# A change to a kernel

A Trainium2 kernel in raw Bass. Each change is traced through the code before it is run; then its result is given, and at the end why.

## The inputs

From the reference program:

~~~python
D_MODEL = 1024
BATCH = 1
SEQ = 256
DEPTH = 2
CHUNK = 64
N_MIXERS = 2
ROPE_THETA = 500000.0
EPS = 1e-6
A_HEADS = 16
A_KV_HEADS = 4
A_HEAD_DIM = 64
A_ROT = A_HEAD_DIM // 4
IDX_HEADS = 8
IDX_DIM = 64
IDX_ROT = IDX_DIM // 4
IDX_TOPK_MAX = 256
IDX_WEIGHT_SCALE = (IDX_HEADS ** -0.5) * (IDX_DIM ** -0.5)
A_QBLK = CHUNK
A_IN = A_HEADS * A_HEAD_DIM + 2 * A_KV_HEADS * A_HEAD_DIM + IDX_HEADS * IDX_DIM + IDX_DIM + IDX_HEADS
B_HEADS = 16
B_NOPE = 64
B_ROPE = 32
B_V = 64
B_Q_LORA = 384
B_KV_LORA = 256
B_QBLK = 128
B_IN = B_Q_LORA + B_KV_LORA + B_ROPE
D_FF = 4 * D_MODEL
N_A = (DEPTH + 1) // 2
N_B = DEPTH // 2
N_META = 16
POOL_WINDOWS = (2, 4, 8, 16)
N_POOL_GROUPS = len(POOL_WINDOWS)
POOL_GROUP = D_MODEL // N_POOL_GROUPS
DIFF_HEAD_DIM = 64
DIFF_HEADS = D_MODEL // (2 * DIFF_HEAD_DIM)
D_FF_2 = 256 * ((8 * D_MODEL // 3 + 255) // 256)
Q_BLOCK = 128
N_POOL_LAYERS = (DEPTH + 1) // 2
N_ATTN_LAYERS = DEPTH // 2
_drawn_inputs = setup_inputs
def setup_inputs(seed=0):
    out = dict(first_inputs(seed))
    for name, value in second_inputs(seed + 1).items():
        if name != "x":
            out[name + "_2"] = value
    return out
def setup_inputs(seed=0):
    import zlib
    import numpy as np
    out = dict(_drawn_inputs(seed))
    spreads = {}
    factors = {'b_q_norm': 8.0,
     'b_kv_norm': 8.0,
     'ffn_norm_post_2': 3.556,
     'mix_norm_post_2': 2.851,
     'attn_lambda_q1_2': 5.519,
     'attn_lambda_k1_2': 5.336,
     'attn_lambda_q2_2': 7.352,
     'attn_subln_2': 5.179}
    for name, (base, spread) in spreads.items():
        noise = np.random.default_rng([zlib.crc32(name.encode()), seed]).standard_normal(out[name].shape)
        drawn = base * np.exp(spread * noise) if base else spread * noise
        out[name] = __import__('jax').numpy.asarray(drawn.astype(out[name].dtype))
    for name, factor in factors.items():
        out[name] = (out[name] * factor).astype(out[name].dtype)
    return out
~~~

## The kernel

This version passes the check below. Parts that the changes do not touch are left out, as marked.

~~~python
from contextlib import ExitStack
import math
import numpy as np
import concourse.bass as bass
from concourse import mybir
F32 = mybir.dt.float32
F32R = mybir.dt.float32r
I32 = mybir.dt.int32
ACT = mybir.ActivationFunctionType
ALU = mybir.AluOpType
AX = mybir.AxisListType
ds = bass.ds
P = 128
D = 1024
KD = D // P
SEQ = 256
META = 16
T2 = SEQ + META
CHUNK = 64
TOPK = 64
EPS = 1e-6
THETA = 500000.0
A_HEADS, A_KV, HD = 16, 4, 64
# ... lines 24 to 28 left out
B_HEADS, B_NOPE, B_ROPE, B_V = 16, 64, 32, 64
# ... lines 30 to 33 left out
D_FF = 4 * D
KF = D_FF // P
D_FF2 = 256 * ((8 * D // 3 + 255) // 256)
KF2 = D_FF2 // P
WINDOWS = (2, 4, 8, 16)
DIFF_HEADS = 8
# ... lines 40 to 50 left out
C_RB = C_RA + P
# ... lines 52 to 57 stand in the diff
         ("b_q_norm", KQL), ("b_kv_norm", KKV), ("attn_subln_2", 1)]
GAIN = {}
_row = 0
for _name, _rows in VEC_A + VEC_B:
    GAIN[_name] = _row
# ... lines 63 to 73 left out
def constants():
# ... lines 75 to 88 left out
    key = np.arange(T2)[None]
    for i in range(2):
# ... lines 91 to 99 stand in the diff
    def __init__(self, tensor, shift):
# ... lines 101 to 107 left out
    def add(self, name, k=1):
        self.n[name] = self.n.get(name, 0) + k
        return self.n[name]
    def get(self, name):
        return self.n.get(name, 0)
# ... lines 113 to 119 left out
    def ffn(i):
        return [Gemm(f"ffn_up{i}", [KD * 256] * KF2, KF2), Gemm(f"ffn_down{i}", [KF2 * P] * KD, KD, "act_evac")]
# ... lines 122 to 135 left out
        g.c0, g.u0, g.r0 = chunk, unit, read[g.reader]
        g.before = dict(read)
# ... lines 138 to 144 left out
def two_blocks_kernel(nc, A, consts, window, out):
    G, SIZES, LANDED = plan()
    N_CHUNKS = len(SIZES)
    ctx = ExitStack()
    with ctx:
# ... lines 150 to 154 left out
        def place(name, shape, dt=F32, offset=None):
            size = 4 * int(np.prod(shape[1:]))
            if offset is None:
                offset = cursor[0]
                cursor[0] += (size + 31) // 32 * 32
                assert cursor[0] <= nc.sbuf_usable_end, name
            return nc.alloc_sbuf_tensor_at(name, shape, dt, offset=offset)
# ... lines 162 to 164 left out
        X = place("x_state", [P, KD, T2])
        XH = place("xg_high", [P, KD, T2], F32R)
# ... lines 167 to 179 stand in the diff
        rstd = place("rstd", [P, T2])
        ta = [place(f"evac_a{i}", [P, 2, T2]) for i in range(2)]
        tb = [place(f"evac_b{i}", [P, 2, T2]) for i in range(2)]
        cosA, sinA, cosB, sinB = (place(n, [P, SEQ]) for n in ("cos_a", "sin_a", "cos_b", "sin_b"))
# ... lines 184 to 186 left out
        rowinv = place("row_inverse", [P, 4, 2])
# ... lines 188 to 190 left out
        region = cursor[0]
# ... lines 192 to 195 left out
        def alias(name, shape, dt=F32):
            t = place(name, shape, dt, offset=sub[0])
            sub[0] += 4 * int(np.prod(shape[1:]))
            assert sub[0] <= region_end, name
            return t
# ... lines 201 to 203 left out
        O = alias("attn_out", [P, 2, D])
        per_layer = sub[0]
        qA = alias("a_q", [P, 8, SEQ])
        kA = alias("a_k", [P, 2, SEQ])
        vA = alias("a_v", [P, 2, KV_COLS])
        qiA = alias("a_qi", [P, 4, SEQ])
        kiA = alias("a_ki", [P, SEQ])
# ... lines 211 to 222 left out
        ssC = alias("c_square_sums", [P, 2, DIFF_HEADS])
        vaC = alias("c_variance", [P, 2, DIFF_HEADS])
        guC = alias("c_guess", [P, 2, DIFF_HEADS])
# ... lines 226 to 235 stand in the diff
        posi = alias("positions_int", [P, SEQ], I32)
        posf = alias("positions_float", [P, SEQ])
        ang = [alias(f"angle{i}", [P, SEQ]) for i in range(2)]
        turns = [alias(f"turns{i}", [P, SEQ]) for i in range(2)]
        half = [alias(f"half_sine{i}", [P, SEQ]) for i in range(2)]
        lrow = alias("lambda_rows", [P, 4, HD])
# ... lines 242 to 247 stand in the diff
        sp = [ctx.enter_context(nc.psum_tensor(f"spare{i}", [P, 2, 512], F32)) for i in range(2)]
        normps = sp[1][:, 1]
        rstd2 = place("rstd_second", [P, T2])
        names = """x_in meta_in vec_in const_in window_in pos_in lambda_in w_landed0 w_landed1 w_high w_low w_used
            dve_evac act_evac part_full ones_set ident_in gain_ready xrow_turned vec_turned x_ready xg_high
# ... lines 253 to 260 stand in the diff
        def _(sp_):
            def load_chunk(c, src, it=None, per=0, parts=None):
                if c >= 2 or it is not None:
                    sp_.wait_ge(S["w_low"], at(c - 1, it, per))
# ... lines 265 to 358 left out
        def _(pe):
            n = Counts()
            def begin(g, but=0):
                for name, value in g.before.items():
                    if value:
                        pe.wait_ge(S[name], value - (but if name == "dve_evac" else 0))
            def wait_unit(g, j, it=None, per=0):
                if j >= 2:
                    pe.wait_ge(S[g.reader], at(g.r0 + j - 1, it, per))
            def three(dst, high_w, low_w, high, low, first, last):
                pe.matmul(dst, high_w, high, start=first, stop=False)
                pe.matmul(dst, high_w, low, start=False, stop=False)
                return pe.matmul(dst, low_w, high, start=False, stop=last)
            def cols(c, a, b):
                return whi[c % 2][:, a:b], wlo[c % 2][:, a:b]
            def sum_squares(T, groups, tokens=False):
                pe.wait_ge(S["sq_read"], n.add("sq_read", groups))
                if tokens:
                    for i in range(2):
                        pe.matmul(sp[1][:, 0, i:i + 1], sqsum[:, i * P:(i + 1) * P], ones[:, 0:1],
                                  start=True, stop=True)
                pe.matmul(normps[:, 0:T], ones[:], sqsum[:, 0:T], start=True, stop=True)\
                    .then_inc(S["norm_sum"], 1)
# ... lines 382 to 391 stand in the diff
                    if between and k in between:
# ... lines 393 to 454 left out
            def ffn(i, T0, T):
                up(G[f"ffn_up{i}"], T0, T, PAIRS, KF2 // 2, *((0, 28) if i == 2 else (7, 0)))
                down(G[f"ffn_down{i}"], T, KF2, 1)
                keep_busy(sp[0][:, 0], 1)
                sum_squares(T, KD)
# ... lines 460 to 540 left out
            g = G["a_in"]
# ... lines 542 to 552 stand in the diff
                if q == 0:
                    pe.wait_ge(S["rope_done"], 3)
# ... lines 555 to 561 left out
            def key_twice(c, k, m):
                return cols(c, k * P, (k + 1) * P), P
# ... lines 564 to 575 stand in the diff
                        pe.matmul(dst, XH[:, k, t], lw, start=False, stop=False)
                        ins = pe.matmul(dst, XL[:, k, t], hw, start=False, stop=k == KD - 1)
# ... lines 578 to 610 stand in the diff
            for j in range(4):
                wide(g, j, META, SEQ, oT_waits() if j == 0 else None)
# ... lines 613 to 615 left out
            wide(g, 0, META, SEQ, xg_waits(SINGLES))
# ... lines 617 to 682 left out
            for j in range(4):
                wide(g, j, META, SEQ, oT_waits() if j == 0 else None)
            mlp(1)
# ... lines 686 to 708 stand in the diff
            g = G["qkv"]
            begin(g)
            keep_busy(sp[0][:, 0], 7)
            wide(g, 0, 0, T2, xg_waits(PAIRS))
            sum_squares(T2, 1)
            pieces = [(i, h) for i in range(2) for h in range(DIFF_HEADS)]
            before = 2 * len(pieces)
# ... lines 716 to 725 left out
            def make_scores(p):
                i, h = pieces[p]
                nk, d0 = (i + 1) * P + META, i * P + META
                if p >= 2:
                    pe.wait_ge(S["exp_done"], before + p - 1)
# ... lines 731 to 736 stand in the diff
            def prob_tiles(i):
                return [(k * P, P) for k in range(i + 1)] + [((i + 1) * P, META)]
            def turn_probs(p):
                pe.wait_ge(S["probs_ready"], p + 1)
                if p >= 2:
                    pe.wait_ge(S["pt_ready"], before + p - 1)
                for slot, (k0, nk) in enumerate(prob_tiles(pieces[p][0])):
                    ins = pe.transpose(acc[0][0:nk, p % 2, slot * P:(slot + 1) * P], Pr[p % 2][:, 0, k0:k0 + nk], ident)
                ins.then_inc(S["pt_full"], 1)
# ... lines 746 to 759 left out
            pe.wait_ge(S["dve_evac"], g.r0 + 9)
# ... lines 761 to 765 left out
            for p in range(N + 2):
# ... lines 767 to 774 stand in the diff
            keep_busy(acc[0][:, 0], 4)
            for i in range(2):
                for half in range(2):
                    pe.wait_ge(S["o_all"], 1 if i == 0 else 2 + half)
                    if i == 0:
                        pe.wait_ge(S["exp_done"], before + N)
# ... lines 781 to 799 left out
        def unit_full(g, j):
            if g.name in ("q_up", "kv_up", "pool"):
                per_chunk = g.units // len(g.sizes)
                if j % per_chunk < per_chunk - 1:
                    done = {"q_up": 0, "kv_up": 4, "pool": 8}[g.name]
                    return S["part_full"], done + j // per_chunk * (per_chunk - 1) + j % per_chunk + 1
                return S["w_used"], g.c0 + j // per_chunk + 1
            chunks = len(g.sizes) // g.units
            return S["w_used"], g.c0 + (j + 1) * chunks
        @block.scalar
        def _(act):
            n = Counts()
            def link(ins):
                ins.then_inc(S["act_step"], 1)
                act.wait_ge(S["act_step"], n.add("act_step"))
            def split(c, it=None, per=0):
                if c >= N_CHUNKS:
                    return
                act.wait_ge(S[f"w_landed{c % 2}"], at(LANDED[c], it, 8 * per))
                if c >= 2:
                    act.wait_ge(S["w_used"], at(c - 1, it, per))
                act.activation(whi[c % 2][:, 0:SIZES[c]], raw[c % 2][:, 0:SIZES[c]], ACT.Copy).then_inc(S["w_high"], 1)
# ... lines 822 to 829 left out
            def xg(gcol, T0, T, waits=(1, 1, 1, 1), high=True):
                for (a, b), k in zip(PAIRS, waits):
                    if k:
                        act.wait_ge(S["x_ready"], n.add("x_ready", k))
                    if high:
                        high_parts(a, b, gcol, T0, T, X)
                    make_squares(a, b, T0, T, D, X)
                n.add("squares")
# ... lines 838 to 1009 left out
            for rows_, table in zip(vec_rows, (VEC_A, VEC_B)):
                a = 0
                for name, k in table:
                    src = A[name]
# ... lines 1014 to 1020 left out
# ... lines 1021 to 1028 stand in the diff
                act.activation(hf[:], ang[r][:], ACT.Sin, scale=0.5).then_inc(S["half_ready"], 1)
# ... lines 1030 to 1035 left out
            act.activation(lam[:, 2:4], lam[:, 0:2], ACT.Exp).then_inc(S["lam_exp"], 1)
            g = G["a_in"]
            root(SEQ, tokens=True)
# ... lines 1039 to 1048 stand in the diff
                if q >= 2:
                    act.wait_ge(S["idx_read"], q - 1)
                nk = (q // 4 + 1) * P
                act.activation(Sm[q % 2][:, :, 0:nk], sp[1][:, :, 0:nk], ACT.Relu).then_inc(S["idx_relu"], 1)
            for j in range(3):
                rope_copy(j, j, 1 if j == 2 else 2)
                split(g.c0 + j + 2)
# ... lines 1056 to 1070 stand in the diff
            out_high()
# ... lines 1072 to 1090 left out
            attention(pieces, lambda i: (i + 1) * P, lambda i: [(0, 2 * (i + 1), P)], None)
# ... lines 1092 to 1115 stand in the diff
                                         scale=gain[:, GAIN["pool_scale_2"] + k:GAIN["pool_scale_2"] + k + 1],
# ... lines 1117 to 1126 stand in the diff
            root(T2)
# ... lines 1128 to 1139 left out
            def exps(p):
                act.wait_ge(S["s_read"], before + p + 1)
                if p >= 2:
                    act.wait_ge(S["pt_full"], before + p - 1)
                nk = (pieces[p][0] + 1) * P + META
                for c in range(2):
                    ins = act.activation(Pr[p % 2][:, c, 0:nk], sp[p % 2][:, c, 0:nk], ACT.Exp,
                                         bias=rowneg[:, p % 4, c:c + 1], accum_out=rowsum[:, p % 4, c:c + 1])
                ins.then_inc(S["exp_done"], 1)
# ... lines 1149 to 1160 stand in the diff
                act.activation(guC[:, i], guC[:, i], ACT.Exp, scale=-0.5).then_inc(S["c_guess"], 1)
            for j in range(11):
                split(g.c0 + j + 2)
                if 4 <= j < 10:
                    i, h = (j - 4) // 2, j % 2
                    nt = META if i == 2 else P
# ... lines 1167 to 1170 left out
            for p in range(N + 3):
                if p < N:
                    exps(p)
                if p == 4:
# ... lines 1175 to 1181 stand in the diff
            n.add("o_full", N)
# ... lines 1183 to 1185 left out
            sq0 = n.get("squares")
            for j in range(4):
                if j < 3:
                    split(g.c0 + j + 2)
                gc = GAIN["mix_norm_post_2"] + KD + 2 * j
# ... lines 1191 to 1202 left out
        def _(dve):
# ... lines 1204 to 1206 left out
            def link(ins):
                ins.then_inc(S["dve_step"], 1)
                dve.wait_ge(S["dve_step"], n.add("dve_step"))
            def split(c, it=None, per=0):
                if c >= N_CHUNKS:
                    return
                dve.wait_ge(S["w_high"], at(c + 1, it, per))
                s = slice(0, SIZES[c])
                dve.tensor_tensor(wlo[c % 2][:, s], raw[c % 2][:, s], whi[c % 2][:, s].bitcast(F32), ALU.subtract)\
                    .then_inc(S["w_low"], 1)
# ... lines 1217 to 1219 left out
            def across(v, tiles):
                return v.unsqueeze(1).to_broadcast([v.shape[0], tiles, v.shape[1]])
# ... lines 1222 to 1239 left out
                dve.tensor_tensor(sqsum[:, 0:T], a, b, ALU.add).then_inc(S["sq_read"], 1)
# ... lines 1241 to 1251 left out
            def xg(gcol, T0, T, then):
                for a, b in PAIRS:
                    low_parts(a, b, gcol, T0, T)
                squares_after(then, T)
# ... lines 1256 to 1258 left out
            def variance(T):
                dve.wait_ge(S["log_made"], n.add("log_made"))
                link(dve.tensor_scalar(var[:, 0:T], normps[:, 0:T], EPS, None, ALU.add))
# ... lines 1262 to 1271 stand in the diff
                                         across(r[0:rows_, 0:T], tiles), ALU.mult)
            def rope(u, rows_, tiles, cos, sin, dst, last=None):
                dve.wait_ge(S["rope_turned"], n.add("rope_turned"))
# ... lines 1275 to 1294 left out
                    dve.tensor_tensor(x, x, acc[(g.u0 + j) % 2][:, :, 0:SEQ], ALU.add).then_inc(S["dve_evac"], 1)
# ... lines 1296 to 1388 left out
                    dve.tensor_tensor(a, acc[(g.u0 + j + 1) % 2][:, :, 0:T], q, ALU.mult).then_inc(S["dve_evac"], 1)
# ... lines 1390 to 1519 left out
            link(dve.tensor_scalar(tokvar[:], sp[1][:, 0, 0:2], EPS, None, ALU.add))
# ... lines 1521 to 1540 stand in the diff
                dve.wait_ge(S["idx_relu"], q + 1)
# ... lines 1542 to 1550 left out
            def select(i, a, b):
                s = score[:, i, 0:(i + 1) * P]
                for _ in range(a, b):
                    link(dve.max(top8[:], s))
# ... lines 1555 to 1569 stand in the diff
                                        tokrstd[:, i:i + 1], IDX_SCALE, ALU.mult, ALU.mult)
# ... lines 1571 to 1601 stand in the diff
                return o[:, 2 * m * HD:(2 * m + 2) * HD].rearrange("p (c d) -> p c d", c=2)
            def four_apart(o, m):
# ... lines 1604 to 1611 stand in the diff
# ... lines 1612 to 1670 left out
            def normed(dst, gcol, T0, T, k):
                return dve.scalar_tensor_tensor(dst, X[:, k, T0:T0 + T], gain[:, gcol + k:gcol + k + 1], rstd[:, 0:T],
                                                ALU.mult, ALU.mult)
# ... lines 1674 to 1677 left out
                    n.add("x_ready")
# ... lines 1679 to 1716 stand in the diff
            post_norm(0, T2, gcol=PRE + KD)
# ... lines 1718 to 1734 left out
                dve.tensor_tensor(dst, src, across(r, 2), ALU.mult).then_inc(S["dve_evac"], 1)
# ... lines 1736 to 1762 left out
                dve.tensor_scalar(vaC[:, i], ssC[:, i], 1 / (2 * HD), EPS, ALU.mult, ALU.add).then_inc(S["c_var"], 1)
# ... lines 1764 to 1775 left out
            for p in range(1, N + 2):
# ... lines 1777 to 1780 left out
                if p >= 2:
# ... lines 1782 to 1790 stand in the diff
            n.add("s_full", N)
# ... lines 1792 to 1794 left out
            dve.wait_ge(S["c_guess"], 2)
# ... lines 1796 to 1835 left out
~~~

## The check

Each version is built for the chip and then run in the instruction-level simulator with its race detector on. The run must end, and the outputs must be finite and agree with the reference within bounds. A version can fail by a data race, a semaphore race, a deadlock, NaN or inf, wrong values, a read of memory that it has not written, or a refusal by the build. The simulator fills memory that was never written with NaN and refuses most reads of bytes that still belong to an earlier tile. The race detector takes semaphore waits and drains, with what follows from them, as order. Queue order serves between TensorE's matmuls and transposes, except in the row-tile case below; on another engine it does not order a compute instruction's write after an earlier compute instruction's read, whatever the distance. It also counts as data races, when nothing orders them, two engines on one PSUM bank and 32-partition quadrant, reads included; two matmuls from different row tiles of one tiling mode into one bank and quadrant; and two Pool instructions in which different Q7 cores both read or both write the same 16 partitions, the cores being counted from each operand's start partition. A wait on an engine's compute instruction covers its earlier compute instructions. Most reads of SBUF or PSUM bytes last written under another tensor's name are refused, padding included.

## Change 1, to the kernel above

~~~diff
--- before.py
+++ after.py
@@ -52,6 +52,8 @@
 C_CHUNK = C_RB + B_QK
 C_CAUSAL = C_CHUNK + 2 * SEQ
 C_ALL = C_CAUSAL + 2 * T2
+TOKENS = [(0, P), (P, P), (2 * P, META)]
+BAND = sum(T2 - t0 for t0, _ in TOKENS)
 VEC_A = [("attn_norm", 2 * KD), ("mlp_norm", 2 * KD), ("final_norm", KD),
          ("ffn_norm_pre_2", 4 * KD), ("ffn_norm_post_2", 4 * KD)]
 VEC_B = [("mix_norm_pre_2", 2 * KD), ("mix_norm_post_2", 2 * KD), ("pool_b_2", KD), ("pool_scale_2", KD),
@@ -91,9 +93,16 @@
         row = (i * P + np.arange(P))[:, None]
         c[:, C_CHUNK + i * SEQ:C_CHUNK + (i + 1) * SEQ] = np.where(key[:, :SEQ] < (row // CHUNK + 1) * CHUNK, 0, NEG)
         c[:, C_CAUSAL + i * T2:C_CAUSAL + (i + 1) * T2] = np.where(key <= row + META, 0, NEG)
-    t = np.arange(T2)
-    window = np.stack([1.0 / np.minimum(t + 1, w) for w in WINDOWS]).astype(np.float32)
-    return c, window
+    band = np.zeros((P, len(WINDOWS) * BAND), np.float32)
+    col = np.arange(T2)[None]
+    for g, w in enumerate(WINDOWS):
+        o = g * BAND
+        for t0, nt in TOKENS:
+            row = t0 + np.arange(nt)[:, None]
+            mean = np.where((row <= col) & (row > col - w), 1.0 / np.minimum(col + 1, w), 0.0) - (row == col)
+            band[0:nt, o:o + T2 - t0] = mean[:, t0:]
+            o += T2 - t0
+    return c, band
 def at(n, it, per):
     return n if it is None else it * per + n
 class Flat:
@@ -167,13 +176,14 @@
         XL = place("xg_low", [P, KD, T2], F32R)
         F = place("mixer_out", [P, KD, T2])
         cst = place("constants", [P, C_ALL])
-        winv = place("window_inverse", [P, len(WINDOWS), T2])
         ones = place("ones", [P, P])
         eps = place("epsilon", [P, 1])
         gain = place("gains", [P, N_VEC_A + N_VEC_B])
         squares = place("squares", [P, KD, T2])
         sq = [squares[:, 2 * i:2 * i + 2] for i in range(2)]
-        sqsum = place("square_sum", [P, T2])
+        sqsum = place("square_sum", [P, 3 * P])
+        tvar, tguess, tstep, trstd = (place(n, [P, 3]) for n in ("tokens_variance", "tokens_guess", "tokens_step",
+                                                                 "tokens_rstd"))
         var = place("variance", [P, T2])
         guess = place("rstd_guess", [P, T2])
         step = place("rstd_step", [P, T2])
@@ -226,10 +236,9 @@
         stC = alias("c_step", [P, 2, DIFF_HEADS])
         rsC = alias("c_rstd", [P, 2, DIFF_HEADS])
         sub[0] = region
-        PAD = max(WINDOWS)
-        hnP = alias("pool_in", [P, KD, PAD + T2])
-        win = [alias(f"pool_sum{i}", [P, KD, PAD + T2]) for i in range(2)]
-        dfP = alias("pool_diff", [P, KD, T2])
+        Z = alias("pool_mixed", [P, 3, D])
+        band = place("pool_band", [P, len(WINDOWS) * BAND], offset=region + 4 * KF2 * T2)
+        assert 4 * (KF2 * T2 + len(WINDOWS) * BAND) <= 4 * KF * SEQ
         sub[0] = region
         meta_rows = alias("meta_rows", [META, D])
         vec_rows = [alias("vector_rows_a", [N_VEC_A, P]), alias("vector_rows_b", [N_VEC_B, P])]
@@ -242,6 +251,7 @@
         lprod = alias("lambda_products", [P, 2, HD])
         xrows = F[:].rearrange("p k t -> p (k t)")[:, 0:2 * D].rearrange("p (i d) -> p i d", i=2)
         vF = F
+        plain = [F[:, 2 * i:2 * i + 2, 0:SEQ] for i in range(4)]
         ident = cst[:, C_ID:C_ID + P]
         rotA, rotB = cst[:, C_RA:C_RA + P], cst[0:B_QK, C_RB:C_RB + B_QK]
         acc = [ctx.enter_context(nc.psum_tensor(f"acc{i}", [P, 2, 512], F32)) for i in range(2)]
@@ -253,8 +263,9 @@
             xg_ready sq_made sq_read norm_sum log_made guess_made dve_step act_step hid_high hid_ready
             gate_silu rope_turned kr_ready kr_spread angle_ready half_ready lam_ready lam_exp v_turned
             v_ready rope_raw rope_read rope_done idx_full idx_relu idx_read s_full s_read exp_done probs_ready
-            pt_full pt_ready o_full o_read o_all o_turned oT_high oT_ready q_ready c_var c_guess pool_ready
-            y_ready y_turned y_rows out_done""".split()
+            pt_full pt_ready o_full o_read o_all o_turned oT_high oT_ready q_ready c_var c_guess pool_full
+            tok_ready z_full z_act z_dve y_kept
+                        c_squares y_ready y_turned y_rows out_done""".split()
         S = {n: sem(n) for n in names}
         block = ctx.enter_context(nc.Block())
         @block.sync
@@ -382,10 +393,13 @@
             def keep_busy(bank, times, width=512):
                 for _ in range(times):
                     pe.matmul(bank[:, 0:width], ones[:], cst[:, 0:width], start=True, stop=True)
-            def wide(g, j, T0, T, ready=None, it=None, per=0, tiles=None, M=2, between=None):
+            def wide(g, j, T0, T, ready=None, it=None, per=0, tiles=None, M=2, between=None, free=None):
                 c, u = g.c0 + j, g.u0 + j
                 pe.wait_ge(S["w_low"], at(c + 1, it, per))
-                wait_unit(g, j, it, per)
+                if free:
+                    pe.wait_ge(*free)
+                else:
+                    wait_unit(g, j, it, per)
                 for k in range(KD):
                     if ready is not None and ready[k] is not None:
                         pe.wait_ge(*ready[k])
@@ -542,11 +556,15 @@
             pe.wait_ge(S["const_in"], 16)
             pe.wait_ge(S["ones_set"], 1)
             keep_busy(sp[0][:, 1], 6)
-            def turn_raw(r, u, tiles):
+            def turn_raw(r, tiles):
                 pe.wait_ge(S["rope_raw"], r + 1)
-                if r >= 2:
-                    pe.wait_ge(S["rope_read"], r - 1)
-                pe.matmul(sp[0][:, r % 2, 0:tiles * SEQ], rotA, ta[r % 2][:, 0:tiles, 0:SEQ], start=True, stop=True)\
+                if r == 7:
+                    bank = acc[1][:, 1]
+                else:
+                    bank = sp[0][:, r % 2]
+                    if r >= 2:
+                        pe.wait_ge(S["rope_read"], r - 1)
+                pe.matmul(bank[:, 0:tiles * SEQ], rotA, plain[r % 4][:, 0:tiles], start=True, stop=True)\
                     .then_inc(S["rope_turned"], 1)
             def index_logits(q):
                 i, m = q // 4, q % 4
@@ -564,12 +582,14 @@
             def values_by_token(j):
                 c, u, wide_ = g.c0 + j, g.u0 + j, KV_COLS + IDX_HEADS
                 pe.wait_ge(S["w_low"], c + 1)
-                wait_unit(g, j)
+                pe.wait_ge(S["rope_raw"], 2)
                 for i in range(2):
                     t = slice(META + i * P, META + (i + 1) * P)
                     for k in range(KD):
                         if i == 0 and k == 4:
-                            turn_raw(2, 2, 1)
+                            turn_raw(2, 1)
+                        if i == 1 and k == 6:
+                            index_logits(0)
                         hw, lw = cols(c, k * wide_, (k + 1) * wide_)
                         dst = acc[u % 2][:, i, 0:wide_]
                         pe.matmul(dst, XH[:, k, t], hw, start=k == 0, stop=False)
@@ -578,33 +598,33 @@
                 ins.then_inc(S["w_used"], 1)
             wide(g, 0, META, SEQ, xg_waits(PAIRS))
             sum_squares(SEQ, 1, tokens=True)
-            wide(g, 1, META, SEQ, between={4: lambda: turn_raw(0, 0, 2)})
-            wide(g, 2, META, SEQ, tiles=key_twice, M=1, between={6: lambda: turn_raw(1, 1, 2)})
+            wide(g, 1, META, SEQ, between={4: lambda: turn_raw(0, 2)})
+            wide(g, 2, META, SEQ, tiles=key_twice, M=1, between={6: lambda: turn_raw(1, 2)}, free=(S["rope_raw"], 1))
             values_by_token(3)
-            wide(g, 4, META, SEQ, between={6: lambda: index_logits(0)})
-            index_logits(1)
+            wide(g, 4, META, SEQ, between={0: lambda: index_logits(1), 5: lambda: index_logits(2)},
+                 free=(S["rope_raw"], 3))
             pe.wait_ge(S["v_ready"], n.add("v_ready"))
-            wide(g, 5, META, SEQ, between={2: lambda: index_logits(2), 4: lambda: turn_raw(3, 4, 2),
-                                           6: lambda: index_logits(3)})
-            wide(g, 6, META, SEQ, between={2: lambda: index_logits(4), 4: lambda: turn_raw(4, 5, 2)})
-            index_logits(5)
-            wide(g, 7, META, SEQ, between={4: lambda: turn_raw(5, 6, 2), 6: lambda: index_logits(6)})
-            wide(g, 8, META, SEQ, between={2: lambda: index_logits(7), 4: lambda: turn_raw(6, 7, 2)})
-            turn_raw(7, 8, 2)
+            wide(g, 5, META, SEQ, between={1: lambda: index_logits(3), 3: lambda: turn_raw(3, 2),
+                                           6: lambda: index_logits(4)})
+            wide(g, 6, META, SEQ, between={2: lambda: index_logits(5), 4: lambda: turn_raw(4, 2),
+                                           6: lambda: index_logits(6)}, free=(S["rope_raw"], 4))
+            wide(g, 7, META, SEQ, between={2: lambda: index_logits(7), 4: lambda: turn_raw(5, 2)},
+                 free=(S["rope_raw"], 5))
+            wide(g, 8, META, SEQ, between={4: lambda: turn_raw(6, 2)}, free=(S["rope_raw"], 6))
+            pe.wait_ge(S["rope_raw"], 7)
+            keep_busy(acc[1][:, 0], 1)
+            turn_raw(7, 2)
             n.add("rope_turned", 8)
             def halves(i):
                 return [(c, k * P, P) for c in range(2) for k in range(i + 1)]
             pe.wait_ge(S["idx_relu"], 8)
             pe.wait_ge(S["rope_done"], 7)
-            pe.wait_ge(S["rope_read"], 8)
-            begin(G["a_out"])
-            keep_busy(acc[0][:, 0], 2)
             attention([(i, m) for i in range(2) for m in range(8)],
                       lambda i, m: [(qA[c * HD:(c + 1) * HD, m, i * P:(i + 1) * P],
                                      kA[c * HD:(c + 1) * HD, m // 4, 0:(i + 1) * P]) for c in range(2)],
                       halves,
                       lambda i, m, c, kt, nk: vA[:, kt, (2 * (m // 4) + c) * HD:(2 * (m // 4) + c + 1) * HD],
-                      "exp_done", (2, (S["rope_done"], 8)))
+                      "exp_done", (6, (S["rope_done"], 8)))
             turn_out("o_read", n.get("o_read"))
             keep_busy(acc[0][:, 0], 2)
             g = G["a_out"]
@@ -686,23 +706,42 @@
             keep_busy(sp[0][:, 0], 1)
             sum_squares(SEQ, KD)
             ffn(0, 0, T2)
-            keep_busy(sp[0][:, 0], 13)
-            sum_squares(T2, 1)
             g = G["pool"]
             begin(g)
-            keep_busy(sp[0][:, 0], 17)
+            keep_busy(sp[0][:, 0], 7)
             pe.wait_ge(S["w_low"], g.c0 + 1)
-            for j in range(4):
-                u = g.u0 + j
+            for q in range(4):
                 pe.wait_ge(S["xg_ready"], n.add("xg_ready"))
-                wait_unit(g, j)
+                for i, (t0, nt) in enumerate(TOKENS):
+                    c0 = q % 2 * 256
+                    dst = acc[q // 2][:, i, c0:c0 + 256] if i < 2 else sp[0][0:META, q // 2, c0:c0 + 256]
+                    for k in range(2 * q, 2 * q + 2):
+                        hw, lw = cols(g.c0, k * 256, (k + 1) * 256)
+                        t = slice(t0, t0 + nt)
+                        pe.matmul(dst, XH[:, k, t], hw, start=k == 2 * q, stop=False)
+                        pe.matmul(dst, XH[:, k, t], lw, start=False, stop=False)
+                        ins = pe.matmul(dst, XL[:, k, t], hw, start=False, stop=k == 2 * q + 1)
+                if q % 2:
+                    ins.then_inc(S["z_full"] if q == 1 else S["w_used"], 1)
+            pe.wait_ge(S["sq_read"], n.add("sq_read"))
+            for i in range(3):
+                ins = pe.matmul(sp[1][:, 0, i:i + 1], sqsum[:, i * P:(i + 1) * P], ones[:, 0:1], start=True, stop=True)
+            ins.then_inc(S["norm_sum"], 1)
+            keep_busy(sp[1][:, 1], 3)
+            pe.wait_ge(S["window_in"], 16)
+            for j, bank in enumerate((acc[0], sp[0], acc[1], acc[0])):
+                pe.wait_ge(S["z_act"], j // 2 + 1)
+                pe.wait_ge(S["z_dve"], 1 if j == 0 else 2)
+                if j == 3:
+                    pe.wait_ge(S["act_evac"], g.r0 + 1)
                 for m in range(2):
-                    for k in range(2):
-                        a = (2 * j + k) * 256 + m * P
-                        ins = three(acc[u % 2][:, m, 0:T2], *cols(g.c0, a, a + P), XH[:, 2 * j + k, :],
-                                    XL[:, 2 * j + k, :], k == 0, k == 1)
-                ins.then_inc(S["w_used" if j == 3 else "part_full"], 1)
-            keep_busy(sp[0][:, 0], 6)
+                    o, ch = j * BAND, j * 256 + m * P
+                    for i, (t0, nt) in enumerate(TOKENS):
+                        ins = pe.matmul(bank[:, m, t0:T2], Z[0:nt, i, ch:ch + P], band[0:nt, o:o + T2 - t0],
+                                        start=i == 0, stop=i == 2)
+                        o += T2 - t0
+                ins.then_inc(S["pool_full"], 1)
+            keep_busy(sp[1][:, 0], 3)
             sum_squares(T2, 4)
             ffn(1, 0, T2)
             ffn(2, 0, T2)
@@ -731,6 +770,7 @@
                 for c in range(2):
                     r = slice(c * HD, (c + 1) * HD)
                     pe.matmul(sp[p % 2][:, c, 0:nk], qC[r, h, i * P:(i + 1) * P], kC[r, h, 0:nk], start=True, stop=False)
+                for c in range(2):
                     ins = pe.matmul(sp[p % 2][:, c, d0:nk], ident, cst[:, C_CAUSAL + META:C_CAUSAL + META + P],
                                     start=False, stop=True)
                 ins.then_inc(S["s_full"], 1)
@@ -767,8 +807,8 @@
                 if 2 <= p + 1 < N and p:
                     make_scores(p + 1)
                 if 1 <= p <= N:
-                    if p >= 2:
-                        keep_busy(acc[0][:, (p - 1) % 2], 1, 128)
+                    if 2 <= p <= DIFF_HEADS:
+                        keep_busy(acc[0][:, (p - 1) % 2], 1, P)
                     turn_probs(p - 1)
                 if p >= 2:
                     make_out(p - 2)
@@ -1021,8 +1061,6 @@
             for j, name in enumerate(("q1", "k1", "q2", "k2")):
                 act.dma_start(lrow[:, j], A[f"attn_lambda_{name}_2"].rearrange("a d -> (a d)").partition_broadcast(P))\
                     .then_inc(S["lambda_in"], 16)
-            act.dma_start(winv[:].rearrange("p w t -> p (w t)"), window.rearrange("w t -> (w t)")
-                          .partition_broadcast(P)).then_inc(S["window_in"], 16)
             for r, (sn, hf) in enumerate(((sinA, half[0]), (sinB, half[1]))):
                 act.wait_ge(S["angle_ready"], r + 1)
                 act.activation(sn[:], ang[r][:], ACT.Sin)
@@ -1039,10 +1077,9 @@
             def rope_copy(r, j, tiles):
                 sem_, value = unit_full(g, j)
                 act.wait_ge(sem_, value)
-                if r >= 2:
-                    act.wait_ge(S["rope_turned"], r - 1)
-                    act.wait_ge(S["dve_evac"], g.r0 + (j - 1 if r in (2, 5, 6, 7) else j - 2))
-                act.activation(ta[r % 2][:, 0:tiles, 0:SEQ], acc[(g.u0 + j) % 2][:, 0:tiles, 0:SEQ], ACT.Copy)\
+                if r >= 4:
+                    act.wait_ge(S["rope_done"], r - 3)
+                act.activation(plain[r % 4][:, 0:tiles], acc[(g.u0 + j) % 2][:, 0:tiles, 0:SEQ], ACT.Copy)\
                     .then_inc(S["rope_raw"], 1)
             def index_relu(q):
                 act.wait_ge(S["idx_full"], q + 1)
@@ -1056,15 +1093,16 @@
             split(g.c0 + 5)
             sem_, value = unit_full(g, 3)
             act.wait_ge(sem_, value)
-            act.wait_ge(S["dve_evac"], g.r0 + 4)
+            act.wait_ge(S["dve_evac"], g.r0 + 1)
             for i in range(2):
                 ins = act.activation(vA[:, i, :], acc[(g.u0 + 3) % 2][:, i, 0:KV_COLS], ACT.Identity,
                                      scale=tokrstd[:, i:i + 1])
             ins.then_inc(S["v_ready"], 1)
+            index_relu(0)
             for j in range(4, 9):
                 rope_copy(j - 1, j, 2)
                 split(g.c0 + j + 2)
-                for q in {4: (0, 1, 2), 5: (3, 4), 6: (5, 6), 7: (7,)}.get(j, ()):
+                for q in {4: (1, 2), 5: (3, 4), 6: (5, 6), 7: (7,)}.get(j, ()):
                     index_relu(q)
             pieces = [(i, m) for i in range(2) for m in range(8)]
             attention(pieces, lambda i: (i + 1) * P, lambda i: [(0, 2 * (i + 1), P)], None)
@@ -1092,24 +1130,31 @@
             out_high()
             residual(G["b_out"], GAIN["mlp_norm"] + KD, G["mlp_up1"].c0 + 1)
             mlp(1, None)
+            act.wait_ge(S["w_used"], G["mlp_down1"].c0 + 2 * KD)
+            act.dma_start(band[:], window).then_inc(S["window_in"], 16)
             root(SEQ)
             PRE = GAIN["ffn_norm_pre_2"]
             xg(PRE, 0, T2)
             split(G["ffn_up0"].c0 + 1)
             ffn(0, 0, T2)
-            xg(None, 0, T2, high=False)
+            xg(GAIN["mix_norm_pre_2"], 0, T2)
             split(G["ffn_up1"].c0)
-            root(T2)
-            for j in range(4):
-                act.wait_ge(S["pool_ready"], j + 1)
-                act.activation(XH[:, 2 * j:2 * j + 2, :], dfP[:, 2 * j:2 * j + 2, :], ACT.Copy)\
-                    .then_inc(S["xg_high"], 1)
+            act.wait_ge(S["norm_sum"], n.add("norm_sum"))
+            act.activation(tguess[:], sp[1][:, 0, 0:3], ACT.Ln, bias=eps[:]).then_inc(S["log_made"], 1)
+            act.wait_ge(S["log_made"], n.add("log_made"))
+            act.activation(tguess[:], tguess[:], ACT.Exp, scale=-0.5).then_inc(S["guess_made"], 1)
             g = G["pool"]
-            sq0 = n.get("squares")
-            for j in range(4):
-                sem_, value = unit_full(g, j)
-                act.wait_ge(sem_, value)
-                bank = acc[(g.u0 + j) % 2]
+            act.wait_ge(S["tok_ready"], 1)
+            act.wait_ge(S["z_full"], 1)
+            act.activation(Z[:, 0, 0:512], acc[0][:, 0, :], ACT.Identity, scale=trstd[:, 0:1])
+            act.activation(Z[0:META, 2, 0:512], sp[0][0:META, 0, :], ACT.Identity, scale=trstd[0:META, 2:3])\
+                .then_inc(S["z_act"], 1)
+            act.wait_ge(S["w_used"], g.c0 + 1)
+            act.activation(Z[:, 0, 512:D], acc[1][:, 0, :], ACT.Identity, scale=trstd[:, 0:1]).then_inc(S["z_act"], 1)
+            for j, bank in enumerate((acc[0], sp[0], acc[1], acc[0])):
+                act.wait_ge(S["pool_full"], j + 1)
+                if j >= 2:
+                    act.wait_ge(S["y_kept"], j - 1)
                 for m in range(2):
                     k = 2 * j + m
                     ins = act.activation(ta[j % 2][:, m, :], bank[:, m, 0:T2], ACT.Identity,
@@ -1117,10 +1162,6 @@
                                          bias=gain[:, GAIN["pool_b_2"] + k:GAIN["pool_b_2"] + k + 1])
                 ins.then_inc(S["act_evac"], 1)
                 act.wait_ge(S["act_evac"], g.r0 + j + 1)
-                for m in range(2):
-                    k = 2 * j + m
-                    gc = GAIN["mix_norm_post_2"] + k
-                    act.activation(F[:, k, :], ta[j % 2][:, m, :], ACT.Identity, scale=gain[:, gc:gc + 1])
                 par = n.add("squares") % 2
                 act.wait_ge(S["sq_read"], n.get("squares") - 2)
                 act.activation(sq[par][:], ta[j % 2][:], ACT.Square, scale=D ** -0.5).then_inc(S["sq_made"], 1)
@@ -1149,12 +1190,18 @@
             def keep_out(p):
                 i, h = pieces[p]
                 act.wait_ge(S["o_full"], before + p + 1)
-                if p:
-                    act.wait_ge(S["o_read"], before + p)
-                act.activation(O[:, i, h * P:(h + 1) * P], acc[1][:, p % 2, 0:P], ACT.Identity,
-                               scale=rowinv[:, p % 4, 0:1])
+                ins = act.activation(O[:, i, h * P:(h + 1) * P], acc[1][:, p % 2, 0:P], ACT.Identity,
+                                     scale=rowinv[:, p % 4, 0:1])
+                if i == 0:
+                    ins.then_inc(S["o_read"], 1)
+                    return
+                act.wait_ge(S["o_read"], before + p)
                 act.activation(ta[0][:, 0, 0:P], acc[1][:, p % 2, 0:P], ACT.Square, scale=rowinv[:, p % 4, 0:1],
                                accum_out=ssC[:, i, h:h + 1]).then_inc(S["o_read"], 1)
+            def block_squares():
+                act.wait_ge(S["o_read"], before + DIFF_HEADS)
+                act.activation(F[:, 0:4, 0:SEQ], O[:, 0, :].rearrange("p (k t) -> p k t", k=4), ACT.Square)\
+                    .then_inc(S["c_squares"], 1)
             def out_guess(i):
                 act.wait_ge(S["c_var"], i + 1)
                 link(act.activation(guC[:, i], vaC[:, i], ACT.Ln))
@@ -1175,7 +1222,9 @@
                     split(g.c0 + 13)
                 if p >= 3:
                     keep_out(p - 3)
-                if p == 12:
+                if p == 11:
+                    block_squares()
+                if p == 13:
                     out_guess(0)
             n.add("s_read", N)
             n.add("pt_full", N)
@@ -1262,10 +1311,15 @@
             def refine(dst, T):
                 dve.wait_ge(S["guess_made"], n.add("guess_made"))
                 newton(dst[:, 0:T], guess[:, 0:T], var[:, 0:T], step[:, 0:T])
-            def newton(dst, g_, v, s):
+            def newton(dst, g_, v, s, done=None):
                 link(dve.scalar_tensor_tensor(s, g_, -0.5, v, ALU.mult, ALU.mult))
                 link(dve.tensor_tensor(s, s, g_, ALU.mult))
-                link(dve.scalar_tensor_tensor(dst, s, 1.5, g_, ALU.add, ALU.mult))
+                ins = dve.scalar_tensor_tensor(dst, s, 1.5, g_, ALU.add, ALU.mult)
+                if done:
+                    ins.then_inc(S[done], 1)
+                    dve.wait_ge(S[done], 1)
+                else:
+                    link(ins)
             def scaled(g, j, dst, rows_, tiles, r, T, it=None, per=0):
                 unit_wait(g, j, it, per)
                 return dve.tensor_tensor(dst, acc[(g.u0 + j) % 2][0:rows_, 0:tiles, 0:T],
@@ -1521,20 +1575,19 @@
             newton(tokrstd[:], tokguess[:], tokvar[:], tokstep[:])
             dve.tensor_tensor(cosA[:], cosA[:], rstd[:, 0:SEQ], ALU.mult)
             link(dve.tensor_tensor(sinA[:], sinA[:], rstd[:, 0:SEQ], ALU.mult))
-            def times_cos(r, j, tiles):
-                dve.wait_ge(S["rope_raw"], r + 1)
+            def rope_raw(r, tiles, dst):
+                dve.wait_ge(S["rope_turned"], r + 1)
                 if r >= 2:
                     dve.wait_ge(S["rope_done"], r - 1)
-                dve.tensor_tensor(tb[r % 2][:, 0:tiles, 0:SEQ], ta[r % 2][:, 0:tiles, 0:SEQ],
-                                  across(cosA[:], tiles), ALU.mult).then_inc(S["dve_evac"], 1)
-            def add_turned(r, tiles, dst):
-                dve.wait_ge(S["rope_turned"], r + 1)
-                part = sq[r % 2][:, 0:tiles, 0:SEQ]
-                dve.tensor_tensor(part, sp[0][:, r % 2, 0:tiles * SEQ].rearrange("p (k t) -> p k t", k=tiles),
+                x, y = tb[r % 2][:, 0:tiles, 0:SEQ], sq[r % 2][:, 0:tiles, 0:SEQ]
+                bank = acc[1][:, 1] if r == 7 else sp[0][:, r % 2]
+                dve.tensor_tensor(x, plain[r % 4][:, 0:tiles], across(cosA[:], tiles), ALU.mult)\
+                    .then_inc(S["dve_evac"], 1)
+                dve.tensor_tensor(y, bank[:, 0:tiles * SEQ].rearrange("p (k t) -> p k t", k=tiles),
                                   across(sinA[:], tiles), ALU.mult).then_inc(S["rope_read"], 1)
                 dve.wait_ge(S["rope_read"], r + 1)
                 dve.wait_ge(S["dve_evac"], g.r0 + r + (1 if r < 3 else 2))
-                dve.tensor_tensor(dst, tb[r % 2][:, 0:tiles, 0:SEQ], part, ALU.add).then_inc(S["rope_done"], 1)
+                dve.tensor_tensor(dst, x, y, ALU.add).then_inc(S["rope_done"], 1)
             def index_score(q):
                 i, m = q // 4, q % 4
                 nk = (i + 1) * P
@@ -1555,15 +1608,12 @@
                     link(dve.match_replace(s, top8[:], s, TAKEN))
                 if b == TOPK // 8:
                     link(dve.tensor_scalar(hide[:, i, 0:(i + 1) * P], s, TAKEN / 2, NEG, ALU.is_gt, ALU.mult))
-            times_cos(0, 0, 2)
             split(g.c0 + 2)
-            add_turned(0, 2, qiA[:, 0:2])
-            times_cos(1, 1, 2)
+            rope_raw(0, 2, qiA[:, 0:2])
             split(g.c0 + 3)
-            add_turned(1, 2, qiA[:, 2:4])
-            times_cos(2, 2, 1)
+            rope_raw(1, 2, qiA[:, 2:4])
             split(g.c0 + 4)
-            add_turned(2, 1, kiA[:].unsqueeze(1))
+            rope_raw(2, 1, kiA[:].unsqueeze(1))
             unit_wait(g, 3)
             for i in range(2):
                 ins = dve.tensor_scalar(wiA[:, i, :], acc[(g.u0 + 3) % 2][:, i, KV_COLS:KV_COLS + IDX_HEADS],
@@ -1571,31 +1621,26 @@
             ins.then_inc(S["dve_evac"], 1)
             dve.wait_ge(S["dve_evac"], g.r0 + 4)
             split(g.c0 + 5)
-            times_cos(3, 4, 2)
             index_score(0)
             split(g.c0 + 6)
             index_score(1)
-            add_turned(3, 2, kA[:])
             index_score(2)
-            times_cos(4, 5, 2)
+            rope_raw(3, 2, kA[:])
+            index_score(3)
             split(g.c0 + 7)
-            index_score(3)
-            add_turned(4, 2, qA[:, 0:2])
             select(0, 0, 2)
-            times_cos(5, 6, 2)
             index_score(4)
+            rope_raw(4, 2, qA[:, 0:2])
             split(g.c0 + 8)
             index_score(5)
-            add_turned(5, 2, qA[:, 2:4])
             select(0, 2, 4)
-            times_cos(6, 7, 2)
             index_score(6)
+            rope_raw(5, 2, qA[:, 2:4])
             split(g.c0 + 9)
             index_score(7)
-            add_turned(6, 2, qA[:, 4:6])
             select(0, 4, TOPK // 8)
-            times_cos(7, 8, 2)
-            add_turned(7, 2, qA[:, 6:8])
+            rope_raw(6, 2, qA[:, 4:6])
+            select(1, 0, 2)
             n.add("rope_turned", 8)
             pieces = [(i, m) for i in range(2) for m in range(8)]
             def side_by_side(o, m):
@@ -1604,8 +1649,10 @@
                 eight = o[:, 512 * (m // 4):512 * (m // 4 + 1)].rearrange("p (c r d) -> p c r d", c=2, r=4)
                 return eight[:, :, m % 4]
             def beside_scores(p):
-                if p < TOPK // 8:
-                    select(1, p, p + 1)
+                if p == 1:
+                    rope_raw(7, 2, qA[:, 6:8])
+                elif p < TOPK // 8:
+                    select(1, p + (p == 0) * 2 + (p > 0), p + (p == 0) * 2 + (p > 0) + 1)
                 if p == TOPK // 8:
                     split(g.c0 + 10)
             attention(pieces, A_SCALE, lambda i: (i + 1) * P, lambda i: hide[:, i, 0:(i + 1) * P], outs_of(four_apart),
@@ -1679,38 +1726,27 @@
             PRE = GAIN["ffn_norm_pre_2"]
             x_done()
             xg(PRE, 0, T2, G["ffn_up0"].c0 + 1)
-            ffn(0, 0, T2)
-            for buf in (hnP, win[0], win[1]):
-                link(dve.memset(buf[:, :, 0:PAD], 0.0))
+            ffn(0, 0, T2, gcol=GAIN["mix_norm_pre_2"])
             fold_squares(4, KD, T2)
-            variance(T2)
+            dve.wait_ge(S["log_made"], n.add("log_made"))
+            link(dve.tensor_scalar(tvar[:], sp[1][:, 0, 0:3], EPS, None, ALU.add))
+            dve.wait_ge(S["guess_made"], n.add("guess_made"))
+            newton(trstd[:], tguess[:], tvar[:], tstep[:], "tok_ready")
+            g = G["pool"]
+            dve.wait_ge(S["z_full"], 1)
+            dve.tensor_scalar(Z[:, 1, 0:512], acc[0][:, 1, :], trstd[:, 1:2], None, ALU.mult).then_inc(S["z_dve"], 1)
+            dve.wait_ge(S["w_used"], g.c0 + 1)
+            dve.tensor_scalar(Z[:, 1, 512:D], acc[1][:, 1, :], trstd[:, 1:2], None, ALU.mult)
+            dve.tensor_scalar(Z[0:META, 2, 512:D], sp[0][0:META, 1, :], trstd[0:META, 2:3], None, ALU.mult)\
+                .then_inc(S["z_dve"], 1)
             split(G["ffn_up1"].c0)
-            refine(rstd, T2)
-            for k in range(KD):
-                ins = normed(hnP[:, k, PAD:], GAIN["mix_norm_pre_2"], 0, T2, k)
-            link(ins)
-            dve.wait_ge(S["window_in"], 16)
-            def pool_low(j):
-                dve.wait_ge(S["xg_high"], n.add("xg_high"))
-                t = (slice(None), slice(2 * j, 2 * j + 2))
-                dve.tensor_tensor(XL[t], dfP[t], XH[t].bitcast(F32), ALU.subtract).then_inc(S["xg_ready"], 1)
-            src = hnP
-            for lvl, w in enumerate(WINDOWS):
-                dst = win[lvl % 2]
-                link(dve.tensor_tensor(dst[:, 2 * lvl:, PAD:], src[:, 2 * lvl:, PAD:],
-                                       src[:, 2 * lvl:, PAD - w // 2:PAD - w // 2 + T2], ALU.add))
-                s, x = (v[:, 2 * lvl:2 * lvl + 2, PAD:] for v in (dst, hnP))
-                d = dfP[:, 2 * lvl:2 * lvl + 2, :]
-                dve.scalar_tensor_tensor(d[:, :, w:], s[:, :, w:], 1 / w, x[:, :, w:], ALU.mult, ALU.subtract)
-                link(dve.tensor_tensor(d[:, :, 0:w], s[:, :, 0:w], across(winv[:, lvl, 0:w], 2), ALU.mult))
-                dve.tensor_tensor(d[:, :, 0:w], d[:, :, 0:w], x[:, :, 0:w], ALU.subtract).then_inc(S["pool_ready"], 1)
-                if lvl:
-                    pool_low(lvl - 1)
-                src = dst
-            dve.wait_ge(S["pool_ready"], 4)
-            pool_low(3)
             clear_sum()
             for j in range(4):
+                dve.wait_ge(S["act_evac"], g.r0 + j + 1)
+                for m in range(2):
+                    gc = GAIN["mix_norm_post_2"] + 2 * j + m
+                    ins = dve.tensor_scalar(F[:, 2 * j + m, :], ta[j % 2][:, m, :], gain[:, gc:gc + 1], None, ALU.mult)
+                ins.then_inc(S["y_kept"], 1)
                 add_squares(2, T2)
             variance(T2)
             refine(rstd, T2)
@@ -1782,9 +1818,12 @@
                     turned(p - 2)
                 if p == 4:
                     split(g.c0 + 13)
-                if p == 11:
+                if p == 12:
+                    dve.wait_ge(S["c_squares"], 1)
+                    link(dve.tensor_reduce(ssC[:, 0].rearrange("p (k h) -> p k h", k=4),
+                                           F[:, 0:4, 0:SEQ].rearrange("p k (h d) -> p k h d", d=P), AX.X, ALU.add))
                     out_variance(0)
-                if p == 13:
+                if p == 14:
                     dve.wait_ge(S["c_guess"], 1)
                     newton(rsC[:, 0], guC[:, 0], vaC[:, 0], stC[:, 0])
                     out_normed(0, 0, DIFF_HEADS)
~~~

### Trace

1. Hunks in order.
- `TOKENS`, `BAND` and the host array `band` replace the window inverse. `winv` is dropped.
- `sqsum` widens to 384 columns. `tvar`, `tguess`, `tstep` and `trstd` are new [P, 3] tiles.
- `Z` and `band` are placed in the region. `plain` is four views of F.
- Semaphores `pool_full`, `tok_ready`, `z_full`, `z_act`, `z_dve`, `y_kept` and `c_squares` are added.
- PE: `wide` gets `free`. `turn_raw` reads `plain`, with r = 7 in `acc[1][:, 1]`. `index_logits` calls move. Pool becomes token-major plus band matmuls. The C mask matmuls split into a second loop.
- ACT: `rope_copy` writes `plain`. The wait before `vA` falls from `g.r0 + 4` to `g.r0 + 1`. Band DMA, Z evacuation, and the C squares of block 0 in one piece.
- DVE: `newton` gets `done`. One `rope_raw` replaces `times_cos` and `add_turned`. The Z halves, F scaling and a C reduce are added.

2. Space. BAND = 272 + 144 + 16 = 432, so band is 4·432·4 = 6912 bytes at region + 4·22·272 = 23936, ending at 30848. The assert compares this with 4·32·256 = 32768 and holds. Z is 12288 bytes from the region start, below band.

3. Accumulator reuse in a_in, taking even units as one acc and odd units as the other. `rope_copy` serves r = 0, 1, 2 for j = 0, 1, 2 and r = 3..7 for j = 4..8. Is each bank free before PE overwrites it?
- j = 2 waits `rope_raw` 1; j = 3 waits 2; j = 4 waits 3.
- j = 5 needs unit 3 read: `v_ready` for ACT, and `wait_unit` on `dve_evac` r0 + 4 for DVE.
- j = 6 waits 4, j = 7 waits 5, j = 8 waits 6, and the final turn waits 7.
- Every value matches the copy that reads that accumulator.

4. `plain` reuse. Copy r = 4 rewrites `plain[0]` after `rope_done` 1, which follows PE's turn (`rope_turned` 1) and DVE's cosine product of r = 0. For r = 7, `plain[3]` waits `rope_done` 4, which is r = 3. Closed by `act.wait_ge(S["rope_done"], r - 3)`.

5. Deadlock around unit 3? PE inside `values_by_token` stops in `turn_raw(2, 1)` for `rope_raw` 3 and `rope_read` 1. ACT makes the copy after unit 2's `w_used`, and DVE's `rope_raw(0)` is past. At i = 1, k = 6 it stops for `rope_done` 3. DVE needs `split(g.c0 + 4)` first, whose ACT half needs `w_used` ≥ c0 + 3, already given by units 0 to 2. PE proceeds.

6. The changed wait before `vA`. `dve_evac` counts: `rope_raw(0)`, `(1)` and `(2)` give r0 + 1, + 2 and + 3; `ins.then_inc(S["dve_evac"], 1)` after the `wiA` pair gives r0 + 4. Before the change, `act.wait_ge(S["dve_evac"], g.r0 + 4)` put ACT's read after DVE's `wiA` read. Now it is `g.r0 + 1`, which covers only `tokrstd` and the r = 0 product. What then separates the two reads?
- ACT: `act.activation(vA[:, i, :], acc[(g.u0 + 3) % 2][:, i, 0:KV_COLS], ...)`, after `unit_full(g, 3)` (w_used c0 + 4) and r0 + 1.
- DVE: `dve.tensor_scalar(wiA[:, i, :], acc[(g.u0 + 3) % 2][:, i, KV_COLS:KV_COLS + IDX_HEADS], ...)`, after `rope_raw(2, ...)` and `unit_wait(g, 3)`.
- Each i is one 512-column fp32 bank; with A_KV·HD = 256 value columns the index weights follow in the same bank, on all 128 partitions.

7. Is there an indirect order? DVE before `wiA` waits on `rope_turned` 3, `rope_done`, `rope_read`, `dve_evac` r0 + 3, and `w_high` for chunk c0 + 4, whose ACT instruction precedes the `vA` reads. None follows `vA`. `v_ready` is awaited in the printed lines by PE before unit 5, not by DVE here. In the other direction ACT waits on nothing at or after `wiA`. Its `split(g.c0 + 5)` needs `w_landed` for c0 + 5, which depends on `w_low` of an earlier chunk, before `wiA`. The body of `unit_wait` is left out, but its use is the generic wait for a full unit. So both engines are released by PE's last matmul of unit 3 and may read banks 0 and 1 of the same accumulator together. The Trainium skill's PSUM page says ScalarE and VectorE reads of one bank and quadrant collide even at disjoint columns, and the check counts that as a data race.

8. Pool phase. q = 0, 1 fill `acc[0]` and sp[0] bank 0; q = 2, 3 fill `acc[1]` and sp[0] bank 1. After `z_full`, ACT reads acc[0] bank 0 and sp[0] bank 0 while DVE reads acc[0] bank 1. After `w_used`, ACT reads acc[1] bank 0, and DVE reads acc[1] bank 1 and sp[0] bank 1. No bank is shared. Band j = 0 waits z_act 1 and z_dve 1; j = 1 waits 1 and 2; j = 2 waits 2 and 2; j = 3 adds act_evac r0 + 1. Values: the band equals window mean minus identity, and both rstd and the projection are linear.

9. `ta[j % 2]` at j = 2 is rewritten after ACT's own Square of j = 0 read it. ACT's queue order would not serve, but its wait on `act_evac` r0 + 2 at j = 1 completes an instruction after that Square. DVE's read is closed by `y_kept`.

10. Token sums read `sqsum[:, 256:384]`, yet the folds write only 272 columns. Columns 272 to 383 need `clear_sum()`, which takes no width; its body is left out, so nothing is concluded. This would in any case come after step 6.

11. C phase. `block_squares` waits `o_read` for the eight outputs of block 0; DVE waits `c_squares` before the reduce over F and links it before `out_variance(0)`. For i = 0, `keep_out` no longer writes `ta[0]`, so its dropped wait costs nothing. The mask matmuls keep start False after both banks are started.

12. Weighing. Step 6 is met in the first layer and rests on printed waits: the one order between two readers of the same PSUM banks was lowered below the DVE read. The detector should report it on any schedule. Step 10 is later and only possible. The forecast is a data race on the unit-3 accumulator.

Verdict before the run: it fails with a data race (chance of passing: 5 in 100).

### Result

The version failed with a data race.

~~~text
PsumBankConflict: PSUM bank conflict (core 0): Activation READ(acc1) and the earlier DVE READ(acc1) both use PSUM bank 2, partitions 0-31, and nothing orders them: the earlier instruction is DVE instruction #72 and engine Activation is only synchronized with DVE instructions through #71.
Prior Instruction I-9119 : DVE TensorScalarPtr wait:S[w_used]>=4 out=[dt.float32@a_wi_104_set:[[16, 128], [1, 8]]] in=[dt.float32@acc1_set+256:[[1024, 128], [1, 8]], dt.float32@token_rstd_89_set:[[2, 128], [1, 1]], 0.04419417382415922] op0=AluOpType.mult reverse0=False op1=AluOpType.mult reverse1=False apply_transpose=False is_tensor_scalar_addr=False is_scalar_tensor_tensor=False is_tensor_tensor_scan=False negate_second_output=False 
Current Instruction I-7251 : ACT Activation wait:S[dve_evac]>=1 out=[dt.float32@a_v_101_set:[[512, 128], [1, 256]]] in=[dt.float32@acc1_set:[[1024, 128], [1, 256]], 0, dt.float32@token_rstd_89_set:[[2, 128], [1, 1]], 0] func=ActivationFunctionType.Identity 
~~~

## Trying a fix

Step 6 found this: `S[dve_evac]>=1` is the lowered `g.r0 + 1`, `a_wi` at `acc1_set+256` is DVE #72. Restoring `g.r0 + 4` orders the `vA` reads after both `wiA` reads. Separately, `index_relu(1)`, `(3)` and `(5)` come too late for PE inside units 4 to 6.

~~~diff
--- before.py
+++ after.py
@@ -1094,5 +1094,5 @@
             sem_, value = unit_full(g, 3)
             act.wait_ge(sem_, value)
-            act.wait_ge(S["dve_evac"], g.r0 + 1)
+            act.wait_ge(S["dve_evac"], g.r0 + 4)
             for i in range(2):
                 ins = act.activation(vA[:, i, :], acc[(g.u0 + 3) % 2][:, i, 0:KV_COLS], ACT.Identity,
@@ -1101,8 +1101,10 @@
             index_relu(0)
             for j in range(4, 9):
+                if j < 8:
+                    index_relu(2 * j - 7)
                 rope_copy(j - 1, j, 2)
                 split(g.c0 + j + 2)
-                for q in {4: (1, 2), 5: (3, 4), 6: (5, 6), 7: (7,)}.get(j, ()):
-                    index_relu(q)
+                if j < 7:
+                    index_relu(2 * j - 6)
             pieces = [(i, m) for i in range(2) for m in range(8)]
             attention(pieces, lambda i: (i + 1) * P, lambda i: [(0, 2 * (i + 1), P)], None)
~~~

Count `g.r0 + 4` covers both `wiA` reads, and DVE reaches them without `v_ready`. The hidden risk was a deadlock: `index_logits(2)` inside unit 4 reuses `sp[1]`, so it likely waits for `index_relu(1)`, which stood behind unit 4's own `rope_copy`. Each odd relu now precedes that copy; its `idx_read` needs are met earlier. Unprinted `clear_sum` may still leave `sqsum` columns 272 to 383 unwritten. Chance of passing: 70 in 100.

The patched version passed the check.

The run confirms the two hunks together; the patched version was not run on a chip. Restoring `g.r0 + 4` cures the race and gives up the overlap of the `vA` and `wiA` reads. The relu hunk guesses at `index_logits`' left-out wait, and no run tested it alone; moving `index_relu(7)` too was not needed. At p = 7 `beside_scores` still runs `select(1, 8, 9)`, a ninth round after `hide` is written.

## Why change 1 failed

The deciding rule comes from the check and the collision rule on the Trainium skill's PSUM page: two engines reading one bank and quadrant must be ordered, even at disjoint columns. Before the change, ACT's wait for the fourth `dve_evac` count supplied that order.

On a chip no wait keeps the two reads apart once unit 3's last matmul completes. If they overlap, the skill page gives `PSUM_COLLISION`, status 1004 and mostly wrong read data. Not run on a chip.

The trace in hindsight. The forecast of a data race was right. Step 6 found the lowered wait and both reads, and step 7 excluded an indirect order. Step 7 assumed the left-out body of `unit_wait`; the printed `wait:S[w_used]>=4` confirms it. Step 5 looked for a deadlock only around unit 3; no step followed the moved `index_logits` calls against ACT's `index_relu` order in units 4 to 7, and no run shows whether that order alone would have stopped the kernel. Step 10 left open whether `sqsum` columns 272 to 383 are written. The patched version keeps those lines and passes, so in the simulator that doubt does not fail the check. The pool and C phases of steps 8, 9 and 11 also stand unchanged there.

To carry over. When a change lowers a semaphore wait in front of a PSUM read, list which instruction gives each count passed over, and check whether one of them, or an instruction before it that the old wait covered, reads or writes the same bank and 32-partition quadrant from another engine, even at other columns, with no other wait to order the two.
